# Seven-product gate and up path: two of the four weight sums move from vector adds to accumulating DMAs on the GpSimd queue

A Trainium2 kernel in raw Bass, reviewed for correctness before it was run.

## The reference

~~~python
import math
import jax, jax.numpy as jnp
from jax import lax
import numpy as np
D_MODEL = 1024
BATCH = 1
SEQ = 512
DEPTH = 2
DEC_BATCH = 1
DEC_SEQ = 32
PAST_LEN = 256
CHUNK = 64
HEAD_DIM = 64
H_A = 8
H_B = 4
H_C = 16
D_A = H_A * HEAD_DIM
D_B = H_B * 2 * HEAD_DIM
D_C = H_C * HEAD_DIM
IN_AB = 3 * D_A + 3 * D_B
IN_C = 3 * D_C + H_C
A_LEFT_CHUNKS = 8
A_PAST = A_LEFT_CHUNKS * CHUNK
A_BAND = A_PAST + CHUNK
REL_CLIP = 128
D_FF = 2816
N_SUB = 3
MACARON_W = 0.5
Q_BLOCK = 128
EPS = 1e-6
NEG_INF = -1e30
FORGET_BIAS_INIT = 3.0
ATTN_SCALE = HEAD_DIM ** -0.5
kernel_name = 'hybrid_chunk_stream_encoder_step'
def _rmsnorm(x, g):
    x32 = x.astype(jnp.float32)
    y = x32 * lax.rsqrt(jnp.mean(x32 * x32, axis=-1, keepdims=True) + EPS)
    return (y * g.astype(jnp.float32)).astype(x.dtype)
def _swiglu(h, wg, wu, wd):
    return (jax.nn.silu(h @ wg) * (h @ wu)) @ wd
def _alibi_slopes(n):
    return jnp.asarray([2.0 ** (-8.0 * (i + 1) / n) for i in range(n)], jnp.float32)
def _lambda_init(li):
    return 0.8 - 0.6 * math.exp(-0.3 * li)
def _ada(c, w, b):
    mod = jax.nn.silu(c) @ w + b
    return mod.reshape(c.shape[0], N_SUB, 3, c.shape[-1])
def _sub_in(x, mod, i, g_pre):
    return _rmsnorm(x, g_pre) * (1.0 + mod[:, i, 1][:, None]) + mod[:, i, 0][:, None]
def _sub_out(x, mod, i, g_post, out, res_w):
    return x + res_w * (1.0 + mod[:, i, 2][:, None]) * _rmsnorm(out, g_post)
def _blocks(a):
    b, s = a.shape[:2]
    return jnp.moveaxis(a.reshape((b, s // Q_BLOCK, Q_BLOCK) + a.shape[2:]), 1, 0)
def _unblocks(a):
    a = jnp.moveaxis(a, 0, 1)
    return a.reshape((a.shape[0], a.shape[1] * a.shape[2]) + a.shape[3:])
def _band(a):
    b, s = a.shape[:2]
    nc = s // CHUNK
    ap = jnp.pad(a, ((0, 0), (A_PAST, 0), (0, 0), (0, 0)))
    ac = ap.reshape((b, nc + A_LEFT_CHUNKS, CHUNK) + a.shape[2:])
    return jnp.concatenate([ac[:, j:j + nc] for j in range(A_LEFT_CHUNKS + 1)], axis=2)
def _chunk_relpos_core(q, k, v, q_pos, k_pos, valid, table):
    rel = jnp.clip(q_pos[:, None] - k_pos[None, :], -REL_CLIP, REL_CLIP) + REL_CLIP
    bias = table.astype(jnp.float32)[:, rel]
    s = jnp.einsum('bcqhd,bckhd->bchqk', q, k).astype(jnp.float32) * ATTN_SCALE + bias[None, None]
    s = jnp.where(valid[None, :, None, None, :], s, NEG_INF)
    p = jax.nn.softmax(s, axis=-1).astype(v.dtype)
    return jnp.einsum('bchqk,bckhd->bcqhd', p, v)
def _diff_core(q, k, v, q_pos, k_pos, lam, slopes):
    s = jnp.einsum('bqhid,bkhid->bhiqk', q, k).astype(jnp.float32) * ATTN_SCALE
    dist = jnp.abs(q_pos[:, None] - k_pos[None, :]).astype(jnp.float32)
    s = s - slopes[None, :, None, None, None] * dist[None, None, None]
    vis = (k_pos[None, :] // CHUNK) <= (q_pos[:, None] // CHUNK)
    s = jnp.where(vis, s, NEG_INF)
    p = jax.nn.softmax(s, axis=-1)
    attn = (p[:, :, 0] - lam * p[:, :, 1]).astype(v.dtype)
    return jnp.einsum('bhqk,bkhd->bqhd', attn, v)
def _forget_core(q, k, v, dq, dk, q_pos, k_pos):
    s = jnp.einsum('bqhd,bkhd->bhqk', q, k).astype(jnp.float32) * ATTN_SCALE
    s = s + jnp.swapaxes(dq, 1, 2)[..., :, None] - jnp.swapaxes(dk, 1, 2)[..., None, :]
    s = jnp.where(k_pos[None, :] <= q_pos[:, None], s, NEG_INF)
    p = jax.nn.softmax(s, axis=-1).astype(v.dtype)
    return jnp.einsum('bhqk,bkhd->bqhd', p, v)
def _mixer_ab(h, w_in, w_out, relpos, lam_vec, subln, lam_init, cache):
    bsz, t = h.shape[:2]
    proj = h @ w_in
    qa, ka, va, qb, kb, vb = jnp.split(
        proj, [D_A, 2 * D_A, 3 * D_A, 3 * D_A + D_B, 3 * D_A + 2 * D_B], axis=-1)
    qa = qa.reshape(bsz, t, H_A, HEAD_DIM)
    ka = ka.reshape(bsz, t, H_A, HEAD_DIM)
    va = va.reshape(bsz, t, H_A, HEAD_DIM)
    qb = qb.reshape(bsz, t, H_B, 2, HEAD_DIM)
    kb = kb.reshape(bsz, t, H_B, 2 * HEAD_DIM)
    vb = vb.reshape(bsz, t, H_B, 2 * HEAD_DIM)
    lv = lam_vec.astype(jnp.float32)
    lam = jnp.exp(jnp.sum(lv[0] * lv[1])) - jnp.exp(jnp.sum(lv[2] * lv[3])) + lam_init
    slopes = _alibi_slopes(H_B)
    if cache is None:
        nc = t // CHUNK
        valid = (jnp.arange(nc)[:, None] * CHUNK - A_PAST + jnp.arange(A_BAND)[None, :]) >= 0
        out_a = _chunk_relpos_core(qa.reshape(bsz, nc, CHUNK, H_A, HEAD_DIM), _band(ka), _band(va),
                                   A_PAST + jnp.arange(CHUNK), jnp.arange(A_BAND), valid, relpos)
        pos = jnp.arange(t)
        kb4 = kb.reshape(bsz, t, H_B, 2, HEAD_DIM)
        out_b = _unblocks(lax.map(lambda xs: _diff_core(xs[0], kb4, vb, xs[1], pos, lam, slopes),
                                  (_blocks(qb), pos.reshape(-1, Q_BLOCK))))
        w = min(A_PAST, t)
        new = (ka[:, t - w:], va[:, t - w:], kb, vb)
    else:
        cak, cav, cbk, cbv = cache
        past = cbk.shape[1]
        w = cak.shape[1]
        q_pos = past + jnp.arange(t)
        k_pos_a = jnp.concatenate([past - w + jnp.arange(w), q_pos])
        ka_all = jnp.concatenate([cak, ka], axis=1)[:, None]
        va_all = jnp.concatenate([cav, va], axis=1)[:, None]
        out_a = _chunk_relpos_core(qa[:, None], ka_all, va_all, q_pos, k_pos_a,
                                   jnp.ones((1, w + t), dtype=bool), relpos)
        kb_all = jnp.concatenate([cbk, kb], axis=1).reshape(bsz, past + t, H_B, 2, HEAD_DIM)
        vb_all = jnp.concatenate([cbv, vb], axis=1)
        out_b = _diff_core(qb, kb_all, vb_all, q_pos, jnp.arange(past + t), lam, slopes)
        new = (ka, va, kb, vb)
    out_a = out_a.reshape(bsz, t, D_A)
    out_b = (_rmsnorm(out_b, subln) * (1.0 - lam_init)).reshape(bsz, t, D_B)
    return jnp.concatenate([out_a, out_b], axis=-1) @ w_out, new
def _mixer_c(h, w_in, b_f, w_out, cache):
    bsz, t = h.shape[:2]
    proj = h @ w_in
    q, k, v, fl = jnp.split(proj, [D_C, 2 * D_C, 3 * D_C], axis=-1)
    q = q.reshape(bsz, t, H_C, HEAD_DIM)
    k = k.reshape(bsz, t, H_C, HEAD_DIM)
    v = v.reshape(bsz, t, H_C, HEAD_DIM)
    logf = jax.nn.log_sigmoid(fl.astype(jnp.float32) + b_f.astype(jnp.float32))
    if cache is None:
        dcum = jnp.cumsum(logf, axis=1)
        pos = jnp.arange(t)
        out = _unblocks(lax.map(lambda xs: _forget_core(xs[0], k, v, xs[1], dcum, xs[2], pos),
                                (_blocks(q), _blocks(dcum), pos.reshape(-1, Q_BLOCK))))
    else:
        ck, cv, clf = cache
        past = ck.shape[1]
        dpast = jnp.cumsum(clf.astype(jnp.float32), axis=1)
        dpast = dpast - dpast[:, -1:]
        dq = jnp.cumsum(logf, axis=1)
        out = _forget_core(q, jnp.concatenate([ck, k], axis=1), jnp.concatenate([cv, v], axis=1),
                           dq, jnp.concatenate([dpast, dq], axis=1),
                           past + jnp.arange(t), jnp.arange(past + t))
    return out.reshape(bsz, t, D_C) @ w_out, (k, v, logf)
def setup_inputs(seed: int = 0) -> dict:
    key = jax.random.key(seed)
    ks = jax.random.split(key, 32)
    n_even = (DEPTH + 1) // 2
    n_odd = DEPTH // 2
    a_win = min(A_PAST, PAST_LEN)
    def nrm(k, shape, s):
        return jax.random.normal(k, shape, jnp.float32) * s
    return {
        'x_prompt': nrm(ks[0], (BATCH, SEQ, D_MODEL), 1.0),
        'x_sample': nrm(ks[1], (DEC_BATCH, DEC_SEQ, D_MODEL), 1.0),
        'c_prompt': nrm(ks[2], (BATCH, D_MODEL), 1.0),
        'c_sample': nrm(ks[3], (DEC_BATCH, D_MODEL), 1.0),
        'cache_a_k': nrm(ks[4], (n_even, DEC_BATCH, a_win, H_A, HEAD_DIM), 1.0),
        'cache_a_v': nrm(ks[5], (n_even, DEC_BATCH, a_win, H_A, HEAD_DIM), 1.0),
        'cache_b_k': nrm(ks[6], (n_even, DEC_BATCH, PAST_LEN, H_B, 2 * HEAD_DIM), 1.0),
        'cache_b_v': nrm(ks[7], (n_even, DEC_BATCH, PAST_LEN, H_B, 2 * HEAD_DIM), 1.0),
        'cache_c_k': nrm(ks[8], (n_odd, DEC_BATCH, PAST_LEN, H_C, HEAD_DIM), 1.0),
        'cache_c_v': nrm(ks[9], (n_odd, DEC_BATCH, PAST_LEN, H_C, HEAD_DIM), 1.0),
        'cache_c_logf': jax.nn.log_sigmoid(FORGET_BIAS_INIT + nrm(ks[10], (n_odd, DEC_BATCH, PAST_LEN, H_C), 1.0)),
        'w_ada': nrm(ks[11], (DEPTH, D_MODEL, 3 * N_SUB * D_MODEL), 0.1 * D_MODEL ** -0.5),
        'b_ada': nrm(ks[12], (DEPTH, 3 * N_SUB * D_MODEL), 0.02),
        'norm_pre': 1.0 + nrm(ks[13], (DEPTH, N_SUB, D_MODEL), 0.05),
        'norm_post': 1.0 + nrm(ks[14], (DEPTH, N_SUB, D_MODEL), 0.05),
        'ffn_w_gate': nrm(ks[15], (DEPTH, 2, D_MODEL, D_FF), D_MODEL ** -0.5),
        'ffn_w_up': nrm(ks[16], (DEPTH, 2, D_MODEL, D_FF), D_MODEL ** -0.5),
        'ffn_w_down': nrm(ks[17], (DEPTH, 2, D_FF, D_MODEL), D_FF ** -0.5),
        'w_in_ab': nrm(ks[18], (n_even, D_MODEL, IN_AB), D_MODEL ** -0.5),
        'w_out_ab': nrm(ks[19], (n_even, D_A + D_B, D_MODEL), (D_A + D_B) ** -0.5),
        'relpos_a': nrm(ks[20], (n_even, H_A, 2 * REL_CLIP + 1), 0.2),
        'lambda_b': nrm(ks[21], (n_even, 4, HEAD_DIM), 0.1),
        'subln_b': 1.0 + nrm(ks[22], (n_even, 2 * HEAD_DIM), 0.05),
        'w_in_c': nrm(ks[23], (n_odd, D_MODEL, IN_C), D_MODEL ** -0.5),
        'b_f': FORGET_BIAS_INIT + nrm(ks[24], (n_odd, H_C), 0.5),
        'w_out_c': nrm(ks[25], (n_odd, D_C, D_MODEL), D_C ** -0.5),
    }
def reference(x_prompt, x_sample, c_prompt, c_sample,
              cache_a_k, cache_a_v, cache_b_k, cache_b_v, cache_c_k, cache_c_v, cache_c_logf,
              w_ada, b_ada, norm_pre, norm_post, ffn_w_gate, ffn_w_up, ffn_w_down,
              w_in_ab, w_out_ab, relpos_a, lambda_b, subln_b, w_in_c, b_f, w_out_c):
    def run(x, c, sample):
        a_k, a_v, b_k, b_v, c_k, c_v, c_lf = [], [], [], [], [], [], []
        for li in range(DEPTH):
            mod = _ada(c, w_ada[li], b_ada[li])
            h = _sub_in(x, mod, 0, norm_pre[li, 0])
            x = _sub_out(x, mod, 0, norm_post[li, 0],
                         _swiglu(h, ffn_w_gate[li, 0], ffn_w_up[li, 0], ffn_w_down[li, 0]), MACARON_W)
            h = _sub_in(x, mod, 1, norm_pre[li, 1])
            j = li // 2
            if li % 2 == 0:
                cache = (cache_a_k[j], cache_a_v[j], cache_b_k[j], cache_b_v[j]) if sample else None
                out, new = _mixer_ab(h, w_in_ab[j], w_out_ab[j], relpos_a[j], lambda_b[j], subln_b[j],
                                     _lambda_init(li), cache)
                a_k.append(new[0]); a_v.append(new[1]); b_k.append(new[2]); b_v.append(new[3])
            else:
                cache = (cache_c_k[j], cache_c_v[j], cache_c_logf[j]) if sample else None
                out, new = _mixer_c(h, w_in_c[j], b_f[j], w_out_c[j], cache)
                c_k.append(new[0]); c_v.append(new[1]); c_lf.append(new[2])
            x = _sub_out(x, mod, 1, norm_post[li, 1], out, 1.0)
            h = _sub_in(x, mod, 2, norm_pre[li, 2])
            x = _sub_out(x, mod, 2, norm_post[li, 2],
                         _swiglu(h, ffn_w_gate[li, 1], ffn_w_up[li, 1], ffn_w_down[li, 1]), MACARON_W)
        return (x, jnp.stack(a_k), jnp.stack(a_v), jnp.stack(b_k), jnp.stack(b_v),
                jnp.stack(c_k), jnp.stack(c_v), jnp.stack(c_lf))
    y_prompt, p_a_k, p_a_v, p_b_k, p_b_v, p_c_k, p_c_v, p_c_logf = run(x_prompt, c_prompt, False)
    y_sample, s_a_k, s_a_v, s_b_k, s_b_v, s_c_k, s_c_v, s_c_logf = run(x_sample, c_sample, True)
    return (y_prompt, y_sample,
            p_a_k, p_a_v, p_b_k, p_b_v, p_c_k, p_c_v, p_c_logf,
            s_a_k, s_a_v, s_b_k, s_b_v, s_c_k, s_c_v, s_c_logf)
_drawn_inputs = setup_inputs
def setup_inputs(seed=0):
    import zlib
    import numpy as np
    out = dict(_drawn_inputs(seed))
    spreads = {}
    factors = {'relpos_a': 2.927}
    for name, (base, spread) in spreads.items():
        noise = np.random.default_rng([zlib.crc32(name.encode()), seed]).standard_normal(out[name].shape)
        drawn = base * np.exp(spread * noise) if base else spread * noise
        out[name] = __import__('jax').numpy.asarray(drawn.astype(out[name].dtype))
    for name, factor in factors.items():
        out[name] = (out[name] * factor).astype(out[name].dtype)
    return out
~~~

## The kernel before

This version passed the check below.

Parts that the change does not touch are left out, as marked.

~~~python
from contextlib import ExitStack
import numpy as np
import concourse.bass as bass
from concourse import mybir
F32 = mybir.dt.float32
F32R = mybir.dt.float32r
I32 = mybir.dt.int32
ALU = mybir.AluOpType
ACT = mybir.ActivationFunctionType
AX = mybir.AxisListType
P = 128
DM = 1024
KT = DM // P
SEQ, DEC, PAST = 512, 32, 256
TOK = SEQ + DEC
HALF = TOK // 2
GRAIN = HALF - 2 * P
NG = 4
GT = HALF // NG
QT = SEQ // P
D_FF = 2816
FT = D_FF // P
HD = 64
REL = 128
NSUB = 6
EPS = 1e-6
NEG = -1e30
LAM_INIT = 0.2
PSLOTS = 4
NRAW, NREG = 4, 3
KIND = ["ffn", "ab", "ffn", "ffn", "c", "ffn"]
JOB = 512
JOB_U = 4
JB = JOB // P
START = (0, 2, 1, 3)
X_ACT = (2, 4, 6)
WARM = 66
WARM_X = 2
NJOB = 2 * 9 * DM // JOB
HEAD = 3
OUT_PART = {"ab": {1: ((0, 0),), 2: ((0, 1),), 4: ((0, 2),), 5: ((0, 3),), 7: ((0, 4),), 8: ((0, 5),), 10: ((0, 6),),
                   11: ((1, 0),), 12: ((1, 1),), 13: ((1, 2),), 14: ((1, 3), (1, 4)), 15: ((1, 5), (1, 6))},
            "c": {s: ((s // 7, s % 7),) for s in range(14)}}
OUT_LAST = {"ab": 3, "c": 6}
DCH = ((0, 8), (8, 7), (15, 7))
ONCE = {"ffn": 6, "ab": 2, "c": 2}
POOL_X = [(6, 7)] * 6
APART = {"ffn": (7,), "ab": (6, 7), "c": (6, 7)}
NORM_V = [(0, 1)] * 5 + [(0, 1, 2, 3)]
FL_DECAY = 15
STEPS = 14
LIN_STEPS = 12
SCORE_STEPS = {0: 2, 2: 2, 4: 4, 8: 2}
TURN_STEPS = {"a": (4, 8, 12), "c": (4, 8, 12), "b": (5, 9, 13), None: (4, 8, 12)}
GU_JOBS = {0: {f: 4 + i for i, f in enumerate((4, 6, 8, 10, 12, 14, 16, 18))},
# ... lines 56 to 58 left out
DN_JOBS = {0: {4 * i: 12 + i for i in range(4)}, 2: {5 * i: 22 + i for i in range(3)},
           3: {5 * i: 31 + i for i in range(3)}, 5: {4: 35}}
SEVEN = {5: range(6, FT)}
LATE = (range(12, 17), range(17, FT), ())
PARTS = ("P1", "P5", "P6", "P3", "P7", "P2", "P4")
JOB_ORDER = list(START) + list(range(4, NJOB))
JOB_POS = {n: i for i, n in enumerate(JOB_ORDER)}
ITEMS = 2 * HEAD + FT - HEAD
def by_seven(j, f):
    return f in SEVEN.get(j, ())
def first_seven(j):
    return SEVEN[j][0] if j in SEVEN else None
def pair_number(j, f):
    return sum(len(r) for q, r in SEVEN.items() if q < j) + f - SEVEN[j][0]
def ffn_index(j):
# ... lines 74 to 224 left out
def program(nc, ins, outs):
# ... lines 226 to 230 left out
    U = ws.units
    def colblocks(w):
        return w.rearrange("(k p) (f n) -> f p k n", p=P, n=P)
    ada_d = [w_ada[l].rearrange("(u k p) (c n) -> c u p k n", p=P, n=JOB, k=2) for l in range(2)]
    gate_d = {j: colblocks(ffn_wg[j // 3, (j % 3) // 2]) for j in (0, 2, 3, 5)}
    up_d = {j: colblocks(ffn_wu[j // 3, (j % 3) // 2]) for j in (0, 2, 3, 5)}
    down_d = {j: colblocks(ffn_wd[j // 3, (j % 3) // 2]) for j in (0, 2, 3, 5)}
    inab_d = colblocks(w_in_ab[0])
# ... lines 239 to 242 left out
    rel_rows = nc.dram_tensor("rel_rows", (8, 384), F32, kind="Internal").ap()
    rel_scratch = nc.dram_tensor("rel_scratch", (8, P, 384), F32, kind="Internal").ap()
    dec_scratch = nc.dram_tensor("decay_scratch", (16, SEQ + PAST + DEC), F32, kind="Internal").ap()
# ... lines 246 to 259 left out
    with ExitStack() as ctx:
        def sem(name):
            return ctx.enter_context(nc.semaphore(name))
# ... lines 263 to 267 left out
        def sb(name, shape, dt=F32):
            t = sb_at(name, shape, dt, cursor[0])
            cursor[0] += (size(shape) + 31) // 32 * 32
            return t
        raw = sb("raw", [P, NRAW, KT, P])
        w_hi = sb("w_hi", [P, NREG, KT, P], F32R)
        w_lo = sb("w_lo", [P, NREG, KT, P], F32R)
# ... lines 275 to 317 left out
        union = cursor[0]
        act_hi = sb("act_hi", [P, FT, TOK], F32R)
        act_lo = sb("act_lo", [P, FT, TOK], F32R)
        end = cursor[0]
        assert end <= nc.sbuf_usable_end, (end, nc.sbuf_usable_end)
# ... lines 323 to 329 left out
        assert slots("l", 2, lo_at) <= lo_at + size([1, KT, TOK])
        assert slots("x", 3, union + size([1, FT + 10, TOK])) <= end
        slots("e", 3, union + 2 * size([1, KT, TOK]))
        for i in range(2):
# ... lines 334 to 349 left out
        def raw_all(u, s):
            r = raw[:, u["slot"], 0:u["tiles"], 0:s.shape[-1]]
            return r.rearrange("p (f h) n -> p f h n", h=2) if len(s.shape) == 4 else r
        act_f = sb_at("act_f", [P, FT, TOK], F32, union + size([1, FT, TOK]))
        t_at = union + size([1, 6, TOK])
        t_hi, t_lo, t_f = {}, {}, {}
# ... lines 356 to 410 left out
        lin = ctx.enter_context(nc.psum_tensor("lin", [P, 4, 512], F32))
        ps_s = ctx.enter_context(nc.psum_tensor("ps_s", [P, 2, 512], F32))
        ps_t = ctx.enter_context(nc.psum_tensor("ps_t", [P, 512], F32))
        ps_o = ctx.enter_context(nc.psum_tensor("ps_o", [P, 512], F32))
# ... lines 415 to 438 left out
        def coef_of(n):
            return n // 6, n % 6 // 2, slice(JB * (n % 2), JB * (n % 2) + JB)
        raw_in = [sem(f"raw_in{k}") for k in range(NRAW)]
        start_in = [sem(f"start_in{k}") for k in range(JOB_U * len(START))]
        unit_done = sem("unit_done")
        hi_done = sem("hi_done")
        hi_half = sem("hi_half")
        lo_done = sem("lo_done")
        const_in = sem("const_in")
        x_in = sem("x_in")
# ... lines 449 to 464 left out
        act_lo_done = sem("act_lo_done")
        y_done = sem("y_done")
        sq_done = sem("sq_done")
        sq_added = sem("sq_added")
        xy_done = sem("xy_done")
        xy_added = sem("xy_added")
        mean_done = sem("mean_done")
        std_done = sem("std_done")
        root_done = sem("root_done")
        spread_done = sem("spread_done")
        rstd_done = sem("rstd_done")
        var_step = sem("var_step")
        var_done = sem("var_done")
        y_norm_p = sem("y_norm_p")
        y_norm_v = sem("y_norm_v")
        x_done_p = sem("x_done_p")
        x_done_v = sem("x_done_v")
        pre_done = sem("pre_done")
        h_hi_done = sem("h_hi_done")
        h_lo_done = sem("h_lo_done")
        t_step = sem("t_step")
        t_hi_done = sem("t_hi_done")
        t_lo_done = sem("t_lo_done")
        w_summed = sem("w_summed")
        part_copied = sem("part_copied")
        gate_summed = sem("gate_summed")
        late_silu = sem("late_silu")
        up_summed = sem("up_summed")
        acc_step = sem("acc_step")
        acc_folded = sem("acc_folded")
        job_summed = sem("job_summed")
        job_coef = sem("job_coef")
        coef = sem("coef")
        kv_evac = sem("kv_evac")
        tr_ps = sem("tr_ps")
        tr_out = sem("tr_out")
        cache_k = [sem(f"cache_k{k}") for k in range(2)]
        cache_v = [sem(f"cache_v{k}") for k in range(2)]
        kv_stored = [sem(f"kv_stored{k}") for k in range(2)]
        lf_stored = sem("lf_stored")
        s_ps = sem("s_ps")
        s_added = sem("s_added")
        s_maxed = sem("s_maxed")
        exp_done = sem("exp_done")
        inv_done = sem("inv_done")
        comb_half = sem("comb_half")
        comb_done = sem("comb_done")
        pv_done = sem("pv_done")
        o_read = sem("o_read")
# ... lines 514 to 680 left out
        def gu_items():
            return [(f, (a,)) for a in (0, 1) for f in range(HEAD)] + [(f, (0, 1)) for f in range(HEAD, FT)]
        items_gu = gu_items()
        def item_banks(i):
# ... lines 685 to 688 left out
        T_ORDER = (3, 1, 2, 4)
# ... lines 690 to 708 left out
        def _(sp):
            def slot_free(u):
# ... lines 711 to 715 left out
                else:
                    sp.wait_ge(lo_done, prev["free"] + 1)
            def load(name, src, cols=P):
                u = U[name]
                assert ws.order[turn[0]] == name, (ws.order[turn[0]], name)
                turn[0] += 1
                slot_free(u)
                sp.dma_start(raw[:, u["slot"], 0:u["tiles"], 0:cols], src).then_inc(raw_in[u["slot"]], 16)
            def load_ada():
                while turn[0] < len(ws.order) and ws.order[turn[0]][0] == "ada":
# ... lines 726 to 728 left out
                    slot_free(u)
                    sp.dma_start(raw[:, u["slot"], 0:KT, :].rearrange("p (k a) n -> p k (a n)", k=2),
                                 job_d(name[1], name[2])).then_inc(raw_in[u["slot"]], 16)
            turn = [0]
            sp.dma_start(c_rows[0:8, :], c_prompt.rearrange("g (k p) -> (g k) p", p=P)).then_inc(const_in, 16)
# ... lines 734 to 745 left out
            load_start(1)
            load(("g", 0, 0), gate_d[0][0])
            load_start(2)
            load_start(3)
            for j, kind in enumerate(KIND):
                if kind == "ffn":
                    for f in range(FT):
                        if j + f > 0:
                            load(("g", j, f), gate_d[j][f])
                        load_ada()
                        load(("u", j, f), up_d[j][f])
                        load_ada()
                        if j == 0 and f == 3:
# ... lines 759 to 797 left out
            sp.wait_ge(lf_stored, 32)
        @block.gpsimd
        def _(pool):
            nc.gpsimd.memset(silu_pad[:], 0.0).then_inc(silu_zero, 1)
            pool.dma_start(bf_col[:], b_f.rearrange("a h -> h a")).then_inc(bf_in, 16)
            nc.gpsimd.memset(ident[:], 0.0).then_inc(pool_const, 1)
            nc.gpsimd.memset(mean_w[:], 1.0 / DM).then_inc(pool_const, 1)
            nc.gpsimd.memset(causal[:], 0.0).then_inc(pool_const, 1)
            nc.gpsimd.memset(eps[:], EPS).then_inc(pool_const, 1)
            nc.gpsimd.memset(zero[:], 0.0).then_inc(pool_const, 1)
            for h in range(4):
                nc.gpsimd.memset(neg_slope[:, h:h + 1], -(2.0 ** (-8.0 * (h + 1) / 4))).then_inc(pool_const, 1)
            pool.wait_ge(pool_const, 9)
            nc.gpsimd.affine_select(out=ident[:], in_=ident[:], compare_op=ALU.not_equal, fill=1.0, base=0,
                                    pattern=[[-1, P]], channel_multiplier=1).then_inc(pool_const, 1)
            nc.gpsimd.affine_select(out=causal[:], in_=causal[:], compare_op=ALU.is_ge, fill=NEG, base=0,
                                    pattern=[[-1, P]], channel_multiplier=1).then_inc(pool_const, 1)
            pool.wait_ge(pool_const, 11)
# ... lines 816 to 819 left out
            def cross(j, m, a):
# ... lines 821 to 823 left out
                if m == 0:
                    nc.gpsimd.tensor_tensor(total, xs, ys, ALU.mult).then_inc(xy_added, 1)
                    return
                pool.wait_ge(xy_added, n - 1)
                q, b = slot_before(j, a, m)
                if q in APART[KIND[j]]:
                    pool.wait_ge(mean_done, 2 + 2 * j + b + 1)
                product = nc.gpsimd.tensor_tensor(xy[:, half(n % 2)], xs, ys, ALU.mult)
                if m in APART[KIND[j]]:
                    product.then_inc(xy_added, 1)
# ... lines 834 to 837 left out
                pool.wait_ge(xy_added, n)
                nc.gpsimd.tensor_tensor(total, total, xy[:, half(n % 2)], ALU.add).then_inc(xy_added, 1)
            xy_n = [0]
            def norm_y(j, a, tiles):
                pool.wait_ge(rstd_done, 2 * j + a + 1)
                for m in tiles:
                    pool.wait_ge(y_done, last_before(j, m, a) + 1)
                    c = end_cols(j, a)
                    nc.gpsimd.tensor_tensor(y[:, m, c], y[:, m, c], rstd[:, a, 0:c.stop - c.start], ALU.mult)\
                        .then_inc(y_norm_p, 1)
            def add_x(j, a, tiles):
                for m in tiles:
                    pool.wait_ge(y_norm_p, y_norms(j, a, m)[0])
                    c = end_cols(j, a)
                    nc.gpsimd.tensor_tensor(x[:, m, c], x[:, m, c], y[:, m, c], ALU.add).then_inc(x_done_p, 1)
            def ffn_end(j):
                for m in range(6):
# ... lines 855 to 887 left out
            def kv(st):
                if st.st < 8:
# ... lines 890 to 894 left out
                    if n == "c":
# ... lines 896 to 899 left out
                        if st.st == 0:
                            for c, landed in ((slice(0, SEQ), dk_in[0]), (slice(SEQ, SEQ + PAST + DEC), dk_rest)):
                                for hh in range(2):
                                    pool.dma_start(dk_b[:, 0, hh, c],
                                                   dec_rows[hh][:, c].broadcast_to([P, c.stop - c.start]))\
                                        .then_inc(landed, 16)
                        for hh in range(2 if st.st else 0):
                            pool.dma_start(dk_b[:, st.new, hh, :],
# ... lines 908 to 910 left out
                    settle(pool)
                    for src, (dp, ds) in zip((k_nat, v_nat), kv_out[n]):
                        pool.dma_start(dp[st.tile_of(0)], src[:, st.new, 0:QT, :]).then_inc(kv_stored[st.new], 16)
                        pool.dma_start(ds[st.tile_of(0)], src[0:DEC, st.new, QT, :]).then_inc(kv_stored[st.new], 16)
            t_n = [0]
            def block_sums(j):
                pool.wait_ge(h_lo_done, 2 * KT * (j + 1))
                first, second = slice(0, 4), slice(4, 8)
                def add(out, left, right, op):
                    nc.gpsimd.tensor_tensor(out, left, right, op).then_inc(t_step, 1)
                    t_n[0] += 1
                    pool.wait_ge(t_step, t_n[0])
                def part(h, tiles, a):
                    return h[:, tiles, half(a)].bitcast(F32)
                for k, tiles in ((3, second), (1, first)):
                    b = 1
                    minus = (first, 1) if k == 3 else (first, 0)
                    add(t_f[k][:], part(h_hi, tiles, b), part(h_hi, *minus), ALU.subtract)
                    add(t_f[k][:], t_f[k][:], part(h_lo, tiles, b), ALU.add)
                    add(t_f[k][:], t_f[k][:], part(h_lo, *minus), ALU.subtract)
                add(t_f[2][:], t_f[3][:], part(h_hi, first, 0), ALU.add)
                add(t_f[2][:], t_f[2][:], part(h_lo, first, 0), ALU.add)
                add(t_f[4][:], t_f[2][:], part(h_hi, second, 0), ALU.subtract)
                add(t_f[4][:], t_f[4][:], part(h_lo, second, 0), ALU.subtract)
            def up_sums(j):
                for f in SEVEN[j]:
                    n = pair_number(j, f)
                    pool.wait_ge(part_copied, 4 * n + 4)
                    nc.gpsimd.tensor_tensor(kept(3), kept(3), kept(2), ALU.add).then_inc(up_summed, 1)
            dec_rows = dec_scratch.rearrange("h (o n) -> h o n", o=1)
            pool.wait_ge(rel_done, 2)
            pool.dma_start(rel_rows[:, :], rel_rev[:]).then_inc(rel_dram, 16)
            for j, kind in enumerate(KIND):
                if kind == "ffn":
                    if j in SEVEN:
                        block_sums(j)
                        up_sums(j)
                    if j + 1 < NSUB:
                        ffn_end(j)
                    else:
                        last_end(j)
                    continue
                pool.wait_ge(unit_done, ws.after(("d", j - 1, 7, 2)))
                if kind == "ab":
                    nc.gpsimd.iota(dist_i[:], pattern=[[-1, SEQ]], base=SEQ - P, channel_multiplier=1)\
                        .then_inc(pool_const, 1)
                else:
                    pool.dma_start(clf_nat[:], cc_logf[0, 0].rearrange("(t q) h -> q t h", q=P)).then_inc(fl_in, 16)
                stages(kv, kind)
                if kind == "c":
                    pool.wait_ge(fl_act, 4)
                    pool.dma_start(pc_lf[0, 0].rearrange("(t q) h -> q t h", q=P), lf_nat[:, 0:QT, :]).then_inc(lf_stored, 16)
# ... lines 963 to 965 left out
        def _(pe):
            steps = [0]
            def out_part(j, m, k):
                u = U["o", j, m]
                if k == 0:
                    pe.wait_ge(lo_done, u["idx"] + 1)
                w_h, w_l = slot_hi[u["hl"]], slot_lo[u["hl"]]
                for n, (w, mv) in enumerate(((w_h, o_hi), (w_h, o_lo), (w_l, o_hi))):
# ... lines 974 to 980 left out
            def chunk(name, halves, out, hi, lo, k0=0, first=True, last=True, gradual=None, mid=None):
                u = U[name]
                if ws.count[name, halves[0]] == min(ws.count[name, 0], ws.count[name, 1]):
                    pe.wait_ge(lo_done, u["idx"] + 1)
                w_h, w_l = slot_hi[u["hl"]], slot_lo[u["hl"]]
                for k in range(u["tiles"]):
# ... lines 987 to 998 left out
            def pair_chunk(names, a, outs, gradual, mid):
                units = [U[name] for name in names]
                if a == 0:
                    for u in units:
                        pe.wait_ge(lo_done, u["idx"] + 1)
                for k in range(KT):
                    pe.wait_ge(h_lo_done, gradual + k + 1)
# ... lines 1006 to 1147 left out
            def part_product(name, unit, kh, out, moving, begins, ready=None):
                u = U[unit]
                pe.wait_ge(lo_done, u["idx"] + 1)
                if ready is not None:
                    pe.wait_ge(*ready)
# ... lines 1153 to 1161 left out
            def seven_products(j, f, i):
                n, base = pair_number(j, f), ITEMS * ffn_index(j)
                x_bank, z_bank, w_bank = seven_banks(n)
                def of_h(tiles, a):
# ... lines 1166 to 1168 left out
                first, second = slice(0, 4), slice(4, 8)
                if f == SEVEN[j][0]:
                    pe.wait_ge(t_lo_done, 4 * (n // len(SEVEN[j]) + 1))
                    pe.wait_ge(gate_read, base + i)
                pe.wait_ge(prod_done, base + i - 1)
# ... lines 1174 to 1193 left out
            def project(j, kind):
# ... lines 1195 to 1197 left out
                for part, group in enumerate(groups_of):
                    for i, (name, halves) in enumerate(group):
# ... lines 1200 to 1204 left out
                        for a in halves:
                            if c == 0:
# ... lines 1207 to 1209 left out
                                elif kind == "ffn":
                                    pe.wait_ge(prod_done if m else gate_read, base + ITEMS)
                                    if j in SEVEN:
                                        pe.wait_ge(prod_done, base + ITEMS - 1)
                        if kind == "ffn" and m == 0 and j not in SEVEN:
                            pe.wait_ge(act_lo_done, base + HEAD + sum(DCH[c]))
                        out = {a: bank(2 * (m % 2) + a) for a in halves}
# ... lines 1217 to 1284 left out
            def stage(st):
# ... lines 1286 to 1289 left out
                def lin_chunk(s, part_half):
# ... lines 1291 to 1293 left out
                    if part == 0 and part_half == 0:
                        pe.wait_ge(lo_done, u["idx"] + 1)
                        pe.wait_ge(kv_evac, evs + (0, 0 if st.st == 1 else -1, 1)[k])
                    kt = 2 * part + part_half
# ... lines 1298 to 1358 left out
                def transpose_probs(j, q):
                    t = order[j][0]
                    slot = (j - 1 if att == "b" else j) % PSLOTS
                    if att == "b":
                        pe.wait_ge(comb_done, st.at("comb") + q + 1)
# ... lines 1364 to 1368 left out
                    if t < QT:
                        for b in range(t + 1):
                            m = nc.tensor.transpose(ps_t[:, b * P:(b + 1) * P], probs[:, slot, b * P:(b + 1) * P], ident[:])
                    else:
                        for b in range(2):
                            nc.tensor.transpose(ps_t[:, b * P:b * P + DEC], probs[0:DEC, slot, b * P:(b + 1) * P],
                                                ident[0:DEC, 0:DEC])
                        m = nc.tensor.transpose(ps_t[0:DEC, 2 * P:2 * P + DEC], probs[0:DEC, slot, PAST:PAST + DEC],
                                                ident[0:DEC, 0:DEC])
                    m.then_inc(tr_ps, 1)
# ... lines 1379 to 1499 left out
                elif n == 1:
                    pe.wait_ge(y_norm_v, y_norms(last, 0, KT - 1)[1])
                elif n < 10:
                    pe.wait_ge(nat_a, min(n - 1, 4) if n < 7 else n - 2)
                else:
                    pe.wait_ge(nat_v, n - 9)
                if n == 2:
                    late_means(last)
                if n == 3:
                    pe.wait_ge(y_done, last_before(last, 7, 1) + 1)
                for k in range(4):
                    m = nc.tensor.transpose(turn_to(n)[0:rows(t), k * P:(k + 1) * P],
                                            (x if src == "x" else y)[:, 4 * a + k, t * P:t * P + rows(t)], ident[:])
                m.then_inc(nat_ps, 1)
        @block.scalar
        def _(act):
            def split(name):
                u = U[name]
                act.wait_ge(raw_in[u["slot"]], u["landed"])
                if u["hl_prev"] is not None:
                    act.wait_ge(unit_done, ws.after(u["hl_prev"]))
                if u["behind"] is not None:
                    act.wait_ge(unit_done, ws.count[u["behind"]])
                if name[0] in "AB":
                    act.wait_ge(w_summed, 4 * pair_number(*name[1:]) + (2 if name[0] == "A" else 4))
                dst = slot_hi[u["hl"]]
                src = raw[:, u["slot"], 4:8, :] if name[0] == "V" else raw_all(u, dst)
                nc.scalar.activation(w_all(dst, u["tiles"]), src, ACT.Copy).then_inc(hi_done, 1)
            def half_split(u, part):
                if part == 0:
                    act.wait_ge(raw_in[u["slot"]], u["landed"])
                    if u["hl_prev"] is not None:
                        act.wait_ge(unit_done, ws.after(u["hl_prev"]))
                t = slice(4 * part, 4 * part + 4)
                nc.scalar.activation(slot_hi[u["hl"]][:, t, :], raw[:, u["slot"], t, :], ACT.Copy)\
                    .then_inc(hi_done if part else hi_half, 1)
            def take(j, m, a):
                n = last_before(j, m, a)
                i = n - 2 * KT * j
                act.wait_ge(unit_done, ws.count[item_unit(j, m), a])
                src = bank(2 * (m % 2) + a)
                gated = j + 1 < NSUB
                if m % JB == 0:
                    act.wait_ge(job_coef, JOB_POS[6 * j + 4 + m // JB] + 1)
                if m == 0:
                    act.wait_ge(mean_done, 2 + 2 * j)
                    dst = sums[:, a, 0:2, :]
                else:
                    q, b = slot_before(j, a, m)
# ... lines 1549 to 1602 left out
            def block_highs(j, ks):
                n = len([q for q in SEVEN if q < j])
                for k in ks:
                    act.wait_ge(t_step, 10 * n + {3: 7, 1: 6, 2: 9, 4: 10}[k])
                    nc.scalar.activation(t_hi[k][:], t_f[k][:], ACT.Copy, scale=-1.0 if k < 3 else 1.0)\
                        .then_inc(t_hi_done, 1)
            def late_high(j, f):
                act.wait_ge(prod_done, ITEMS * ffn_index(j) + item_of(f) + 1)
                act.wait_ge(unit_done, ws.count[(t_of(f), j, FT - 1), 1])
                nc.scalar.activation(act_hi[:, f, :], act_f[:, f, :], ACT.Copy).then_inc(act_hi_done, 1)
            def seven_item(j, f, i):
                n, base = pair_number(j, f), ITEMS * ffn_index(j)
                x_bank, z_bank, _ = seven_banks(n)
                first, last = f == SEVEN[j][0], f == FT - 1
                def keep(part, src, dst):
                    act.wait_ge(unit_done, ws.count[(part, j, f), 1])
# ... lines 1619 to 1648 left out
                nc.scalar.activation(kept(0), kept(0), ACT.Silu).then_inc(gate_read, 1)
                if f + 2 < FT:
                    split(("g", j, f + 2))
            def load_table(n, func):
# ... lines 1653 to 1772 left out
            def gate_up(j):
                head_ffn(j)
                for i in range(2 * HEAD, ITEMS):
# ... lines 1776 to 1789 left out
                    else:
                        split(("g", j, f + 1) if f + 1 < FT else ("d", j, 0, 0))
                    act_part(j, i)
            def project_mixer(j, kind):
# ... lines 1794 to 1802 left out
            def project_ffn(j):
                names = [("d", j, m, c) for m, c in down_units()]
                load_table(2 * j + 1, ACT.Sqrt)
                for i, (m, c) in enumerate(down_units()):
                    if i + 1 < len(names):
                        split(names[i + 1])
                    if j in SEVEN and m == 0:
                        for f in LATE[c]:
                            late_high(j, f)
# ... lines 1812 to 1989 left out
                    nc.scalar.activation(dst[:, 0:QT, :], ps_s[:, k, 0:64].rearrange("p (t h) -> p t h", h=16),
                                         ACT.Copy).then_inc(fl_act, 1)
                    nc.scalar.activation(dst[0:DEC, QT, :], ps_s[0:DEC, k, 64:80], ACT.Copy).then_inc(fl_act, 1)
            for j, kind in enumerate(KIND):
                if kind == "ffn":
                    gate_up(j)
                    project_ffn(j)
                else:
                    stages(stage, kind, empty_forget if kind == "c" else None)
                    if kind == "ab":
                        b_root(3, 4)
                        normed_hi(3, ps_s[:, 0, :], ps_s[:, 1, 0:DEC])
                    project_mixer(j, kind)
        @block.vector
        def _(dve):
            def split(name):
                u = U[name]
                dve.wait_ge(hi_done, u["idx"] + 1)
                w_h, w_l = slot_hi[u["hl"]], slot_lo[u["hl"]]
                src = raw[:, u["slot"], 4:8, :] if name[0] == "V" else raw_all(u, w_l)
                nc.vector.tensor_tensor(w_all(w_l, u["tiles"]), src,
                                        w_all(w_h, u["tiles"]).bitcast(F32), ALU.subtract).then_inc(lo_done, 1)
            def weight_sums(j, f):
                g, u = (raw[:, U[x, j, f]["slot"], :, :] for x in "gu")
                g1, g2, u1, u2 = g[:, 0:4, :], g[:, 4:8, :], u[:, 0:4, :], u[:, 4:8, :]
                done = 4 * pair_number(j, f)
                dve.wait_ge(lo_done, U["V", j, f]["idx"] + 1)
                nc.vector.tensor_tensor(u2, u1, u2, ALU.add).then_inc(w_summed, 1)
                dve.wait_ge(w_summed, done + 1)
                nc.vector.tensor_tensor(u1, g1, u1, ALU.add).then_inc(w_summed, 1)
                dve.wait_ge(w_summed, done + 2)
                nc.vector.tensor_tensor(g1, u2, g1, ALU.add).then_inc(w_summed, 1)
                dve.wait_ge(w_summed, done + 3)
                nc.vector.tensor_tensor(g2, g1, g2, ALU.add).then_inc(w_summed, 1)
            def block_lows(j, ks):
                n = len([q for q in SEVEN if q < j])
                for k in ks:
                    dve.wait_ge(t_hi_done, 4 * n + T_ORDER.index(k) + 1)
                    nc.vector.scalar_tensor_tensor(t_lo[k][:], t_f[k][:], -1.0 if k < 3 else 1.0, t_hi[k][:].bitcast(F32),
                                                   ALU.mult, ALU.subtract).then_inc(t_lo_done, 1)
            def late_low(j, f):
                dve.wait_ge(act_hi_done, ITEMS * ffn_index(j) + item_of(f) + 1)
                nc.vector.tensor_tensor(act_lo[:, f, :], act_f[:, f, :], act_hi[:, f, :].bitcast(F32), ALU.subtract)\
                    .then_inc(act_lo_done, 1)
            def seven_item(j, f, i):
                n, base = pair_number(j, f), ITEMS * ffn_index(j)
                x_bank, z_bank, w_bank = seven_banks(n)
                last = f == FT - 1
                if not last:
                    split(("g", j, f + 1))
                    split(("V", j, f + 1))
                    weight_sums(j, f + 1)
                else:
                    split(("d", j, 0, 0))
                dve.wait_ge(unit_done, ws.count[("P3", j, f), 1])
                dve.wait_ge(part_copied, 4 * n + 3)
                nc.vector.tensor_tensor(kept(1), kept(1), z_bank, ALU.add).then_inc(gate_summed, 1)
                if last:
                    for q in range(6, 9):
                        late_low(j, q)
                else:
                    split(("A", j, f + 1))
                dve.wait_ge(unit_done, ws.count[("P2", j, f), 1])
                nc.vector.tensor_tensor(kept(0), kept(0), w_bank, ALU.add).then_inc(gate_summed, 1)
                dve.wait_ge(late_silu, n + 1)
                dve.wait_ge(up_summed, n + 1)
                nc.vector.scalar_tensor_tensor(act_f[:, f, half(1)], kept(1), -1.0, kept(3), ALU.mult, ALU.mult)
                if last:
                    for q in range(9, 12):
                        late_low(j, q)
                else:
                    split(("B", j, f + 1))
                dve.wait_ge(gate_read, base + i + 1)
                dve.wait_ge(unit_done, ws.count[("P4", j, f), 1])
                nc.vector.scalar_tensor_tensor(act_f[:, f, half(0)], kept(0), -1.0, x_bank, ALU.mult, ALU.mult)\
                    .then_inc(prod_done, 1)
            halves_split = [0]
            def half_split(u, part):
                if part:
                    dve.wait_ge(hi_done, u["idx"] + 1)
                else:
                    halves_split[0] += 1
                    dve.wait_ge(hi_half, halves_split[0])
                t = slice(4 * part, 4 * part + 4)
                i = nc.vector.tensor_tensor(slot_lo[u["hl"]][:, t, :], raw[:, u["slot"], t, :],
                                            slot_hi[u["hl"]][:, t, :].bitcast(F32), ALU.subtract)
                if part:
                    i.then_inc(lo_done, 1)
            coef_n = [0]
            def step(ins):
# ... lines 2080 to 2082 left out
            def accumulate(n, k):
                u = U["ada", n, k]
                nth = JOB_POS[n] - len(START)
                if k == 0 and nth > 0:
                    dve.wait_ge(job_summed, JOB_POS[n])
                dve.wait_ge(raw_in[u["slot"]], u["landed"])
                w = raw[:, u["slot"], 0:KT, :].rearrange("p (k a) n -> p k (a n)", k=2)
                for r in range(4):
                    kt, g = 2 * k + r // 2, r % 2
# ... lines 2092 to 2357 left out
                    if i == HEAD:
                        split(("g", j, HEAD))
                    product(j, i)
                    act_low(j, i)
                split(("u", j, HEAD))
            def gate_up(j):
                head_ffn(j)
                jobs = {2 * f: n for f, n in GU_JOBS[j].items()}
                for i in range(2 * HEAD, ITEMS):
                    f = items_gu[i][0]
                    if by_seven(j, f):
                        seven_item(j, f, i)
                        continue
                    if f > HEAD:
                        split(("u", j, f))
                    p = piece_at(jobs, 2 * f)
                    if p is not None:
                        accumulate(*p)
                    if f + 2 == first_seven(j):
                        block_lows(j, T_ORDER[0:2])
                    if f + 1 == first_seven(j):
                        block_lows(j, T_ORDER[2:4])
                        split(("g", j, f + 1))
                        split(("V", j, f + 1))
                        weight_sums(j, f + 1)
                        split(("A", j, f + 1))
                    else:
                        split(("g", j, f + 1) if f + 1 < FT else ("d", j, 0, 0))
                    p = piece_at(jobs, 2 * f + 1)
                    if p is not None:
                        accumulate(*p)
                    product(j, i)
                    if f + 1 == first_seven(j):
                        split(("B", j, f + 1))
                    act_low(j, i)
                    if f - 2 in GU_JOBS[j]:
                        coefs(GU_JOBS[j][f - 2])
            def project_ffn(j):
                names = [("d", j, m, c) for m, c in down_units()]
                held = None
                for i, (m, c) in enumerate(down_units()):
                    if i + 1 < len(names):
                        split(names[i + 1])
                    if j in SEVEN and m == 0:
                        for f in LATE[c]:
                            late_low(j, f)
                    if held is not None:
                        add_squares(j, held, 0)
                        add_squares(j, held, 1)
                        held = None
# ... lines 2408 to 2675 left out
_INS = ["x_prompt", "x_sample", "c_prompt", "c_sample", "cache_a_k", "cache_a_v", "cache_b_k", "cache_b_v",
# ... lines 2677 to 2679 left out
_OUTS = [(1, SEQ, DM), (1, DEC, DM),
# ... lines 2681 to 2684 left out
def kernel(**inputs):
# ... lines 2686 to 2689 left out
    for name in _INS:
        a = np.ascontiguousarray(inputs[name])
        arrays[f"in_{name}"] = a
        ins.append(nc.dram_tensor(f"in_{name}", a.shape, mybir.dt.from_np(a.dtype), kind="ExternalInput").ap())
    outs = [nc.dram_tensor(f"out_{i}", shape, F32, kind="ExternalOutput").ap() for i, shape in enumerate(_OUTS)]
# ... lines 2695 to 2698 left out
~~~

## The change

The last feed-forward layer forms each gate/up pair from f = 6 on with seven block products, which need four sums of weight blocks. Two of them, gate block 1 plus up block 1 and up block 1 plus up block 2, have both inputs in DRAM. GpSimd therefore issues accumulating DMAs onto the landed `u` slot, which halves the vector engine's share of this work. The vector engine keeps the two chained sums in the `g` slot and does them after splitting unit A, and new semaphores `s1_landed` and `s3_landed` tell the scalar engine when unit A is ready.

~~~diff
--- before.py
+++ after.py
@@ -485,8 +485,10 @@
         t_step = sem("t_step")
         t_hi_done = sem("t_hi_done")
         t_lo_done = sem("t_lo_done")
         w_summed = sem("w_summed")
+        s1_landed = sem("s1_landed")
+        s3_landed = sem("s3_landed")
         part_copied = sem("part_copied")
         gate_summed = sem("gate_summed")
         late_silu = sem("late_silu")
         up_summed = sem("up_summed")
@@ -931,11 +933,23 @@
                 add(t_f[2][:], t_f[3][:], part(h_hi, first, 0), ALU.add)
                 add(t_f[2][:], t_f[2][:], part(h_lo, first, 0), ALU.add)
                 add(t_f[4][:], t_f[2][:], part(h_hi, second, 0), ALU.subtract)
                 add(t_f[4][:], t_f[4][:], part(h_lo, second, 0), ALU.subtract)
+            def landed_sums(j, f):
+                u = U["u", j, f]
+                u1, u2 = raw[:, u["slot"], 0:4, :], raw[:, u["slot"], 4:8, :]
+                pool.wait_ge(raw_in[u["slot"]], u["landed"])
+                pool.wait_ge(s3_landed, 16 * pair_number(j, f))
+                nc.gpsimd.dma_start(u1, gate_d[j][f][:, 0:4, :], accum_op=ALU.add).then_inc(s3_landed, 16)
+                pool.wait_ge(lo_done, U["V", j, f]["idx"] + 1)
+                pool.wait_ge(s1_landed, 16 * pair_number(j, f))
+                nc.gpsimd.dma_start(u2, up_d[j][f][:, 0:4, :], accum_op=ALU.add).then_inc(s1_landed, 16)
             def up_sums(j):
+                landed_sums(j, SEVEN[j][0])
                 for f in SEVEN[j]:
                     n = pair_number(j, f)
+                    if f + 1 < FT:
+                        landed_sums(j, f + 1)
                     pool.wait_ge(part_copied, 4 * n + 4)
                     nc.gpsimd.tensor_tensor(kept(3), kept(3), kept(2), ALU.add).then_inc(up_summed, 1)
             dec_rows = dec_scratch.rearrange("h (o n) -> h o n", o=1)
             pool.wait_ge(rel_done, 2)
@@ -1520,9 +1534,14 @@
                     act.wait_ge(unit_done, ws.after(u["hl_prev"]))
                 if u["behind"] is not None:
                     act.wait_ge(unit_done, ws.count[u["behind"]])
                 if name[0] in "AB":
-                    act.wait_ge(w_summed, 4 * pair_number(*name[1:]) + (2 if name[0] == "A" else 4))
+                    n = pair_number(*name[1:])
+                    if name[0] == "A":
+                        act.wait_ge(s1_landed, 16 * n + 16)
+                        act.wait_ge(s3_landed, 16 * n + 16)
+                    else:
+                        act.wait_ge(w_summed, 2 * n + 2)
                 dst = slot_hi[u["hl"]]
                 src = raw[:, u["slot"], 4:8, :] if name[0] == "V" else raw_all(u, dst)
                 nc.scalar.activation(w_all(dst, u["tiles"]), src, ACT.Copy).then_inc(hi_done, 1)
             def half_split(u, part):
@@ -2010,17 +2029,14 @@
                 nc.vector.tensor_tensor(w_all(w_l, u["tiles"]), src,
                                         w_all(w_h, u["tiles"]).bitcast(F32), ALU.subtract).then_inc(lo_done, 1)
             def weight_sums(j, f):
                 g, u = (raw[:, U[x, j, f]["slot"], :, :] for x in "gu")
-                g1, g2, u1, u2 = g[:, 0:4, :], g[:, 4:8, :], u[:, 0:4, :], u[:, 4:8, :]
-                done = 4 * pair_number(j, f)
-                dve.wait_ge(lo_done, U["V", j, f]["idx"] + 1)
-                nc.vector.tensor_tensor(u2, u1, u2, ALU.add).then_inc(w_summed, 1)
-                dve.wait_ge(w_summed, done + 1)
-                nc.vector.tensor_tensor(u1, g1, u1, ALU.add).then_inc(w_summed, 1)
-                dve.wait_ge(w_summed, done + 2)
+                g1, g2, u2 = g[:, 0:4, :], g[:, 4:8, :], u[:, 4:8, :]
+                n = pair_number(j, f)
+                dve.wait_ge(lo_done, U["g", j, f]["idx"] + 1)
+                dve.wait_ge(s1_landed, 16 * n + 16)
                 nc.vector.tensor_tensor(g1, u2, g1, ALU.add).then_inc(w_summed, 1)
-                dve.wait_ge(w_summed, done + 3)
+                dve.wait_ge(w_summed, 2 * n + 1)
                 nc.vector.tensor_tensor(g2, g1, g2, ALU.add).then_inc(w_summed, 1)
             def block_lows(j, ks):
                 n = len([q for q in SEVEN if q < j])
                 for k in ks:
@@ -2037,9 +2053,8 @@
                 last = f == FT - 1
                 if not last:
                     split(("g", j, f + 1))
                     split(("V", j, f + 1))
-                    weight_sums(j, f + 1)
                 else:
                     split(("d", j, 0, 0))
                 dve.wait_ge(unit_done, ws.count[("P3", j, f), 1])
                 dve.wait_ge(part_copied, 4 * n + 3)
@@ -2048,8 +2063,9 @@
                     for q in range(6, 9):
                         late_low(j, q)
                 else:
                     split(("A", j, f + 1))
+                    weight_sums(j, f + 1)
                 dve.wait_ge(unit_done, ws.count[("P2", j, f), 1])
                 nc.vector.tensor_tensor(kept(0), kept(0), w_bank, ALU.add).then_inc(gate_summed, 1)
                 dve.wait_ge(late_silu, n + 1)
                 dve.wait_ge(up_summed, n + 1)
@@ -2378,10 +2394,10 @@
                     if f + 1 == first_seven(j):
                         block_lows(j, T_ORDER[2:4])
                         split(("g", j, f + 1))
                         split(("V", j, f + 1))
+                        split(("A", j, f + 1))
                         weight_sums(j, f + 1)
-                        split(("A", j, f + 1))
                     else:
                         split(("g", j, f + 1) if f + 1 < FT else ("d", j, 0, 0))
                     p = piece_at(jobs, 2 * f + 1)
                     if p is not None:
~~~

## The check

The check is the build for the chip, then a run in the instruction-level simulator with its race detector on. The run must end, and the outputs must be finite and agree with the reference within bounds. The ways it can end:

A. it passes
B. a data race: two accesses to the same memory (SBUF, PSUM or DRAM) that nothing orders, a PSUM bank conflict among them
C. a semaphore race: a wait that different increments can meet, or an increment or clear that is not ordered with a wait and can change what the wait sees
D. deadlock or hang: instructions wait on each other for ever, whether the build finds the cycle, the simulator stops, or the run times out
E. NaN or inf turns up in an output or on the way
F. wrong values: finite, but they differ from the reference by more than the check allows
G. a read of memory that was never written or still holds another tile's data, or an access out of bounds
H. the build refuses the kernel: no space, an operand or instruction that the hardware rules do not allow, or a check of the builder such as low-precision accumulation
I. the chip stops the program with an error

## The review, before the run

**Values.** The old code computed u2 = u1+u2, u1 = g1+u1, g1 = u2+g1, g2 = g1+g2. The new DMAs add `gate_d[j][f][:, 0:4, :]` onto u1 and `up_d[j][f][:, 0:4, :]` onto u2. Both sources are the original blocks in DRAM, so changing u1 first does not disturb the u2 sum. Shapes are [128, 4, 128] fp32 on both sides, with each destination element named once. The Trainium skill's "DMA: Bandwidth & Descriptors" page allows accumulation only from GpSimd, which is the queue used.

**u1 and u2 before the accumulate.** `pool.wait_ge(raw_in[u["slot"]], u["landed"])` orders both DMAs after the load. Unit V reads only `raw[:, u["slot"], 4:8, :]`, so the early add into tiles 0:4 is disjoint from it. The u2 add waits for V's `lo_done`, which follows V's `hi_done`; both readers are finished.

**Unit A.** The scalar engine waits for `s1_landed` and `s3_landed` at 16n+16. Pool waits for 16n before each new DMA, so each semaphore has one transfer in flight. For n = 0 to 15 the final value is 256.

**w_summed.** There are two increments per pair. The vector engine waits for 2n+1 between its two adds, and unit B waits for 2n+2. The visible waits all agree. The g1 write waits for g's `lo_done`, which also covers the scalar engine's earlier read.

**Slot reuse, the least trusted place.** `weight_sums` now reads u2 after unit A's `lo_done`. If the `u` slot's hidden `free` index is A's, that wait alone would let a reload overwrite u2 under the read. SP order closes this if slots rotate. With four slots and g loaded before u, g(f)'s slot comes round before u(f)'s.

SP must therefore already have waited for B(f)'s `lo_done`. That follows B's `hi_done`, which follows `w_summed` 2n+2, so the u2 read is ordered. Ada loads in between do not change this rotation order. An allocator that chose the earliest-freed slot would break it, and that code is not shown.

**Deadlock: Pool.** `up_sums` issues `landed_sums(f+1)` before waiting for `part_copied` 4n+4. That call needs V(f+1)'s low split, which the vector engine does at the start of `seven_item(f)`, before it waits for `up_summed`. The `u(f+1)` load needs slots released in earlier items. The first call, for f = 6, needs only `block_sums` and the f = 5 splits. `f + 1 < FT` stops the last trip.

**Deadlock: scalar and vector.** B(f+1)'s high split now needs `weight_sums(f+1)`, which comes after the P3 addition and so after `part_copied` 4n+3. The scalar engine must make its third copy before B's high split.

The vector engine takes B's low split after `late_silu`, and the algebra gives copies after P1, P5, P6 and P7. P7 accumulates onto the bank that the third copy reads. A and B appear to swap registers, so B(f+1) would wait for A(f)'s last product, P7. If so, an earlier B split would already have hung the old version. In the f = 5 entry, A, sums, product, B is also acyclic.

**Same-engine hazards.** g1 into g2 is fenced by `w_summed`; g2 into B's low split is fenced through the scalar engine's `hi_done`.

**Numerics and uninitialised reads.** These are the same fp32 additions of the same operands. The accumulate never reads an unwritten slot because of `raw_in`.

**Build.** Two more semaphores are added. The visible declarations suggest roughly 120 to 150 in use, below the 256 on the core, of which some are reserved. The remaining build risks are acceptance of `accum_op` into SBUF and the `landed` key on the `u` unit.

Chances: A 77%, B 9%, C 2%, D 5%, E 1%, F 2%, G 1%, H 3%, I 0%.

Forecast: A.

## The result

The version passed the check. It also gave the right result on a Trainium2 chip.

## Which parts matter

Each of these was run through the same check:

- the change without its part at lines 935 to 938 (from `def up_sums(j):`) of the kernel before: deadlocked ("DeadlockException: Deadlock detected! / simulate(): machine quiescent with 42 timeline(s) still parked — deadlock: /   core 0 I-1007: parked on SemWait { wait: SyncWait { sync_type: semaphore, id: 123, ant_name: Some("lo_done"), wait_mode: sem_ge_imm, wait_value: Some(285), wait_reg: None }, receive_overhead_ns: 0 }")
- the change without its part at lines 1524 to 1524 (from `act.wait_ge(w_summed, 4 * pair_number(*name[1:]) + (2 if name[0] == "A`) of the kernel before: deadlocked ("DeadlockException: Deadlock detected! / simulate(): machine quiescent with 31 timeline(s) still parked — deadlock: /   core 0 I-1007: parked on SemWait { wait: SyncWait { sync_type: semaphore, id: 123, ant_name: Some("lo_done"), wait_mode: sem_ge_imm, wait_value: Some(285), wait_reg: None }, receive_overhead_ns: 0 }")
- the change without its part at lines 2014 to 2022 (from `g1, g2, u1, u2 = g[:, 0:4, :], g[:, 4:8, :], u[:, 0:4, :], u[:, 4:8, :`) of the kernel before: failed with a data race ("RaceCondition: Single-core race (core 0) / WRITE(raw_49) without proper synchronization with prior op READ(raw_49) which is DVE instruction #2539, but this WRITE is only synchronized with DVE instructions through #2538. / Prior Instruction I-31451 : DVE TensorTensor wait:S[hi_done]>=284 out=[dt.float32r@w_lo_51_set:[[3072, 128], [1, 1024]]] in=[dt.float32@raw_49_set+2048:[[4096, 128], [1, 1024]], dt.float32@w_hi_50_set:[[3072, 128], [1, 1024]]] op=AluOpType.subtract  update:S[lo_done]++1")

## Why

**The split of the four sums.** The DMAs replace u1 with g1 + u1 and u2 with u1 + u2, reading g1 and u1 from DRAM. The vector engine keeps `tensor_tensor(g1, u2, g1, ALU.add)` and the chained g2 add. The operands are those of the old version, so the fp32 sums should be the same. Unit A is the whole `u` slot and unit B the whole `g` slot.

**Unit A's gate.** A is now ready when both DMAs have landed: `act.wait_ge(s1_landed, 16 * n + 16)` and the same wait on `s3_landed`. Two runs show that both ends are needed.
- With the old `up_sums`, nothing calls `landed_sums`. For n = 0 the scalar engine waits for 16 on semaphores that stay at 0.
- With the old scalar gate, A of the first pair waits for `w_summed` 2. In vector order, `split(("A", j, f + 1))` comes first and `weight_sums(j, f + 1)`, the only place shown that raises `w_summed`, comes after it. The vector engine waits in A's split for the scalar engine's `hi_done`, and the scalar engine waits for sums that stand behind that split. That is a cycle.

Both runs print the same parked wait, `lo_done` 285. That is a symptom: A's low split never happens, so the count stops. The message does not name the engine.

**The vector engine no longer writes the `u` slot.** This is what the third run decides. With the old body in the new place, `u2 = u1 + u2` follows A's low split, which has just read the whole slot. Its only fence is `dve.wait_ge(lo_done, U["V", j, f]["idx"] + 1)`.

The report says the write is synchronised through #2538 while the read is #2539. That read covers 1024 elements per partition, so it is an eight-tile unit and not V, which reads four tiles. The entry order is g, V, A, so #2538 as V and #2539 as A fits. The writing instruction is not printed, so naming it is an inference.

The new body only reads u2 and writes g1 and g2. Its fence for g1 is `dve.wait_ge(lo_done, U["g", j, f]["idx"] + 1)`. The `s1_landed` wait should give the same order at one remove, because Pool waits for V's `lo_done`, which comes after g's, before it issues that DMA. Dropping the g fence was not run.

**The accumulating DMAs.** `pool.wait_ge(raw_in[u["slot"]], u["landed"])` puts both after the load. The u2 add also waits for V's `lo_done`, after the last read of the original u2. The u1 add needs no such wait, because V reads only tiles 4:8. Pool waits for 16n before each new transfer, so one transfer per semaphore is in flight. The 16 pairs end at 256. Dropping these waits was not run.

**Counts.** `w_summed` rises by two per pair. The chain waits for 2n+1 and unit B for 2n+2.

**Not settled.** The reload of the `u` slot must come after the late u2 read. The `free` index is not visible. The full version passed with the race detector on, so the order holds, but the line that gives it is not shown. If the first pair's units are numbered g, V, A, B with A at 283, then 285 is B's low split, which fits a reload held until B; the message does not say so, nor which slot. That numbering is inferred.

Issuing `landed_sums(j, f + 1)` before the `part_copied` wait was not tested alone. Whether a later issue would hang depends on scalar code left out above.

## On a chip

The version also gave the right result on a Trainium2 chip, so correctness there rests on that run; no timing is shown. The Trainium skill's "DMA: Bandwidth & Descriptors" says that an accumulating DMA reads its destination and writes it later with nothing holding the bytes between. On a chip the sums therefore rest on the `raw_in`, V `lo_done`, `s1_landed` and `s3_landed` waits in the code, and on the order of the slot's reload.

## The review in hindsight

The forecast was right. What decided it was checking both ends of each moved dependency. A's gate was counted as 16n+16 against one transfer per semaphore. `w_summed` was recounted as two per pair. The u2 accumulate was placed after V's `lo_done`. Two of the left-out runs break exactly A's gate.

One sentence can be misread. The review says "`weight_sums` now reads u2 after unit A's `lo_done`". That is true of the vector engine's order, but it is not a wait: before that read the new body waits only for g's `lo_done` and `s1_landed`, and it follows A's low split in program order alone. That is harmless, because both accesses only read u2.

The review did not draw the consequence that the third run points to: a write to the `u` slot in that place, with no wait that covers A's low split, races with it. The contrast is visible in the diff, where the two adds into u1 and u2 disappear in the same change that moves the call after `split(("A", j, f + 1))`.

Its slot-reuse doubt was a fair one. It was closed by an argument about rotation and marked as resting on code not shown. The pass agrees with the conclusion but does not prove that argument.

## What to carry to other kernels

When a producer moves to another engine, move the consumer's wait with it and recount every threshold; here an old gate, or a missing call, ended in deadlock. When a block of work moves past a reader in the same engine's order, list every write in it against that reader: program order alone did not satisfy the race detector. For an accumulating DMA, check at least that it waits for the load that fills its destination and for every reader of the old bytes, that one transfer is in flight per semaphore where a wait names one transfer's count rather than the total, and that every later access to those bytes waits for its full count, itself or at one remove.
